# A change to a kernel

A Trainium2 kernel in raw Bass. Each change is traced through the code before it is run; then its result is given, and at the end why.

## The inputs

From the reference program:

~~~python
D_MODEL = 1024
BATCH = 1
SEQ = 2048
DEPTH = 1
CTX_LEN = 256
GRID_W = 64
D_MIX = D_MODEL
D_MLSTM = D_MIX // 2
D_HYENA = D_MIX - D_MLSTM
MLSTM_HEADS = 4
MLSTM_HEAD_DIM = D_MLSTM // MLSTM_HEADS
MLSTM_CHUNK = 64
N_GATES = 4 * MLSTM_HEADS
SHORT_CONV = 3
HYENA_ORDER = 2
FILTER_BANDS = 8
FILTER_EMB = 1 + 2 * FILTER_BANDS
FILTER_HIDDEN = 64
DECAY_TARGET = 1e-2
FAST_DECAY_PCT = 0.3
SLOW_DECAY_PCT = 1.5
MIN_DECAY = math.log(DECAY_TARGET) / SLOW_DECAY_PCT
MAX_DECAY = math.log(DECAY_TARGET) / FAST_DECAY_PCT
RMS_EPS = 1e-6
SPLIT_SIZES = [2 * D_MLSTM, D_MLSTM, D_MLSTM, D_MLSTM, N_GATES, (HYENA_ORDER + 1) * D_HYENA, D_HYENA]
D_IN = sum(SPLIT_SIZES)
kernel_name = "hybrid_mlstm_hyena_prefix_dit"
~~~

The reference program's inputs, by name, type and shape:

~~~text
x: float32 [1, 2048, 1024]
c: float32 [1, 1024]
ctx: float32 [1, 256, 1024]
c_ctx: float32 [1024]
w_mod: float32 [1, 1024, 3072]
b_mod: float32 [1, 3072]
pre_gain: float32 [1, 1024]
post_gain: float32 [1, 1024]
w_in: float32 [1, 1024, 4624]
b_gates: float32 [1, 16]
conv_qk_w: float32 [1, 3, 1024]
conv_qk_b: float32 [1, 1024]
mh_gain: float32 [1, 512]
hy_conv_w: float32 [1, 3, 1536]
hy_conv_b: float32 [1, 1536]
filt_w1: float32 [1, 17, 64]
filt_b1: float32 [1, 64]
filt_freq: float32 [1, 2, 64]
filt_w2: float32 [1, 64, 64]
filt_b2: float32 [1, 64]
filt_w3: float32 [1, 64, 1024]
filt_bias: float32 [1, 2, 512]
w_out: float32 [1, 1024, 1024]
~~~

## The kernel

This version passes the check below. Parts that the changes do not touch are left out, as marked.

~~~python
from collections import namedtuple
from contextlib import ExitStack
import math
import numpy as np
import concourse.bass as bass
from concourse import mybir
from concourse.alu_op_type import AluOpType as ALU
ACT = mybir.ActivationFunctionType
AX = mybir.AxisListType
F32 = mybir.dt.float32
F32R = mybir.dt.float32r
P = 128
D = 1024
KD = D // P
T_LAT, T_CTX = 2048, 256
T_ALL = T_CTX + T_LAT
NT_CTX, NT_LAT = T_CTX // P, T_LAT // P
# ... lines 18 to 21 left out
CH = 512
EPS = 1e-6
SLOT = 256
N_SLOTS = 18
TILE = 512
HID = 64
HALF_T = T_LAT // 2
# ... lines 29 to 32 left out
N2 = 16
# ... lines 34 to 36 left out
NQ = K1 // 4
def sem_maker(nc, ctx):
    return lambda name: ctx.enter_context(nc.semaphore(name))
def mem_makers(nc, ctx):
    sb = lambda name, shape, dt=F32: ctx.enter_context(nc.sbuf_tensor(name, shape, dt))
    ps = lambda name, shape, dt=F32: ctx.enter_context(nc.psum_tensor(name, shape, dt))
# ... lines 43 to 45 left out
def wait_count(engine, sem, g, per, const):
    if not isinstance(g, int):
        engine.wait_ge(sem, g * per + const)
    elif per * g + const > 0:
        engine.wait_ge(sem, per * g + const)
# ... lines 51 to 74 left out
def project(nc, d, s, svec, hidden):
    with ExitStack() as ctx:
        sb, ps = mem_makers(nc, ctx)
        sem = sem_maker(nc, ctx)
# ... lines 79 to 82 left out
        stage = sb("stage", [P, 3, KD, SLOT])
# ... lines 84 to 92 left out
        feats = second[0:2 * 17, 0:HALF_T]
# ... lines 94 to 111 left out
        ones = spare[:, 0:P]
# ... lines 113 to 122 left out
        rows = [work[:, 0:D], work[:, D:2 * D]] + \
            [stage[:, 2, :, :].rearrange("p k n -> p (k n)")[:, i * D:(i + 1) * D] for i in range(2)]
        bank = [ps(f"bank{i}", [P, TILE]) for i in range(8)]
# ... lines 126 to 459 left out
        def _(act):
            act.wait_ge(small_loaded, 16 * 6)
            act.activation(svec[:, :, :], cvec[:, :, :], ACT.Silu).then_inc(svec_ready, 1)
            def square(j):
                act.wait_ge(x_loaded[row_of(j)], 16 * rows_before(j))
                act.activation(h_lo[:, :, bass.ts(j, P)], rows[row_of(j)].rearrange("p (k t) -> p k t", k=KD),
                               ACT.Square, accum_out=sumsq[:, j:j + 1]).then_inc(ssq_ready, 1)
# ... lines 467 to 589 left out
            def sines(layer):
                for j in range(2):
                    cut = slice(j * TILE, (j + 1) * TILE)
# ... lines 593 to 611 left out
        def _(pool):
            def root(j):
                pool.wait_ge(ssq_ready, j + 1)
                pool.tensor_tensor(rstd[:, j:j + 1], sumsq[:, j:j + 1], power[:, 1:2], ALU.add)\
                    .then_inc(eps_added, 1)
                pool.wait_ge(eps_added, j + 1)
                pool.tensor_tensor(rstd[:, j:j + 1], rstd[:, j:j + 1], power[:, 0:1], ALU.pow)\
                    .then_inc(rstd_ready, 1)
            def low(j):
# ... lines 621 to 640 left out
        def _(dve):
# ... lines 642 to 694 left out
            for n in range(K_TILES + 1):
# ... lines 696 to 699 left out
                if n:
                    m, _, width = k_tile(n - 1)
# ... lines 702 to 716 left out
            def scan_rows():
                row = lambda t, dr, back=False: t[:, dr, ::-1] if back else t[:, dr, :]
# ... lines 719 to 765 left out
            def finish_gate():
                dve.wait_ge(bias_in, 32)
                for c in range(2):
                    cut = slice(c * TILE, (c + 1) * TILE)
# ... lines 770 to 795 left out
            def reduced(layer):
                if layer == 0:
                    dve.wait_ge(cols_out, 16)
                for step in range(6):
                    for j in range(2):
                        cut = slice(j * TILE, (j + 1) * TILE)
# ... lines 802 to 825 left out
def mixer(nc, d, s, out):
    with ExitStack() as ctx:
        sb, ps = mem_makers(nc, ctx)
        sem = sem_maker(nc, ctx)
# ... lines 830 to 866 left out
        root = sb("root_o", [P, 2])
# ... lines 868 to 923 left out
        squared = sem("squared_o")
# ... lines 925 to 941 left out
        def _(sp):
# ... lines 943 to 969 left out
            def load_rows(n):
                b, t = n % 2, lat(n)
                for dr in range(2):
                    src = s["rows"][dr].rearrange("(h c) t -> c h t", h=HEADS)
# ... lines 974 to 1034 left out
        def _(pool):
# ... lines 1036 to 1099 left out
        def _(pe):
# ... lines 1101 to 1143 left out
            def out_part(ks):
                for c in range(2):
                    o, cut = acc[c][:, :], slice(c * TILE, (c + 1) * TILE)
# ... lines 1147 to 1200 left out
        def _(act):
            act.wait_ge(cols_in, 16)
            def weigh_forward(c):
# ... lines 1204 to 1206 left out
                for hd in range(HEADS):
                    ins = act.activation(kw[:, c % 2, 0, hd, :], psK[c % 2][:, hd, :], ACT.Copy,
                                         scale=column(0, 1, c, hd))
# ... lines 1210 to 1266 left out
            def high_hyena(n):
# ... lines 1268 to 1270 left out
                act.copy(y_hi[:, HEADS:KD, :], yh[:, n % 2]).then_inc(yh_hi, 1)
            def high_mlstm(n):
# ... lines 1273 to 1275 left out
                act.copy(y_hi[:, 0:HEADS, :], psY[:, :, :]).then_inc(ym_hi, 1)
# ... lines 1277 to 1296 left out
        def _(dve):
# ... lines 1298 to 1319 left out
            def low_wo(k):
                dve.wait_ge(wo_high, k + 1)
                dve.scalar_tensor_tensor(w_lo[:, k, :], stage_w[:, k, :], gains[:, k:k + 1],
                                         w_hi[:, k, :].bitcast(F32), ALU.mult, ALU.subtract).then_inc(wo_low_m, 1)
# ... lines 1324 to 1343 left out
            def heads_out(n):
# ... lines 1345 to 1352 left out
                dve.scalar_tensor_tensor(dn, size, -1.0, floor, ALU.mult, ALU.max).then_inc(den_step, 1)
# ... lines 1354 to 1358 left out
                dve.tensor_tensor(h.rearrange("p (a b) v -> p a b v", a=2), psN[:, 0, :, :, 0:DH],
                                  dn[:, 0].unsqueeze(3).to_broadcast([P, 2, 2, DH]), ALU.mult).then_inc(h_step, 1)
# ... lines 1361 to 1365 left out
            def products(n):
                dve.wait_ge(s_ready, n + 1)
                dve.wait_ge(e_ready, 2 * n + 2)
                if n:
                    dve.wait_ge(num_ready, n)
                for dr in range(2):
                    ins = dve.tensor_tensor(pm[:, dr], psS[:, :, :], E[:, dr], ALU.mult)
                ins.then_inc(p_ready, 1)
# ... lines 1374 to 1389 left out
            def gate_out(n):
# ... lines 1391 to 1395 left out
                for c in range(2):
                    cut = slice(c * TILE, (c + 1) * TILE)
                    dve.wait_ge(squared, 2 * n + c + 1)
                    dve.tensor_tensor(z[:, b, cut], acc[c][:, :], gate[:, cut], ALU.mult).then_inc(z_ready, 1)
# ... lines 1400 to 1421 left out
                    gate_out(n - 2)
                if n >= 2:
                    residual(n - 2)
GROUPS = CH // P
# ... lines 1426 to 1473 stand in the diff
    places, free, counts = {}, dict(earlier), {"act": 0, "dve": 0}
    for i, tile in enumerate(tiles):
        e, bank = taker(tile), (start + i) % BANKS
        counts[e] += 1
# ... lines 1478 to 1501 stand in the diff
        total = sb("total", [P, P])
        H = sb("H", [P, 2, NQ, P])
        spectrum = sb("spectrum", [P, NQ, P])
        xin = sb("xin", [P, T_LAT])
        x2 = sb("x2", [P, T_LAT])
        zh = sb("zh", [P, T_LAT])
        nat = sb("nat", [P, N2, P])
        x1 = sb("x1", [P, N2, P])
        B = sb("B", [P, NQ, 8, N2])
# ... lines 1511 to 1521 stand in the diff
        const_set = sem("const_set_h")
        group_in = sem("group_in")
# ... lines 1524 to 1531 stand in the diff
        f_scaled = sem("f_scaled")
        f_ready = sem("f_ready")
        gated = sem("gated_h")
        y_out = sem("y_out_h")
        block = ctx.enter_context(nc.Block())
# ... lines 1537 to 1543 stand in the diff
            else:
                wait_count(engine, summed, g, len(GROUP), len(PROLOGUE) + place(g, tile).nth)
            return place(g, tile).bank
        def wait_taken(engine, g, tile, groups_ago=0):
            if tile[0] == "P":
                at = IN_PROLOGUE[tile]
                engine.wait_ge(taken[at.taken_by], at.count)
                return
            at = IN_GROUP[tile] if groups_ago else place(g, tile)
            e = at.taken_by
            wait_count(engine, taken[e], g, TAKEN[e], FIRST[e] + at.count - groups_ago * TAKEN[e])
        def wait_all_taken(engine, g, u, stage, tiles):
            for t in (tiles - 2, tiles - 1):
                wait_taken(engine, g, (u, stage, t))
        def wait_bank(g, tile):
            at = place(g, tile)
            if at.before:
                e, n = at.before
                if tile[0] == "P":
                    nc.tensor.wait_ge(taken[e], n)
                else:
                    wait_count(nc.tensor, taken[e], g, TAKEN[e], FIRST[e] + n)
            return at.bank
# ... lines 1567 to 1573 stand in the diff
                sp.dma_start(xin[:, :], s["hy"][block_row]).then_inc(x_in, 16)
            def load_gates(g):
                sp.dma_start(x2[:, :], s["hy"][g + 2 * GROUPS]).then_inc(gates_in, 16)
                sp.dma_start(zh[:, :], s["zh"][g]).then_inc(gates_in, 16)
            load_group(0)
            sp.dma_start(ident[:, :], d["ident"]).then_inc(start_in, 16)
# ... lines 1580 to 1586 stand in the diff
            load_gates(0)
            def spread_spectrum(g, u):
                for t in range(Q_TILES):
                    wait_taken(sp, g, (u, "f_inner", t))
                    for part in range(2):
                        src = spectrum[part * HALF_P:(part + 1) * HALF_P, 4 * t:4 * t + 4, :]
                        for half in range(2):
# ... lines 1594 to 1628 stand in the diff
                dst = by_k1[wait_bank(g, tile)]
                for i in range(2):
                    mm = pe.matmul(dst[:, i, :, :].rearrange("p a q -> p (a q)"), src[:, 2 * t + i, :], outer[:, :],
                                   start=True, stop=True)
                mm.then_inc(summed, 1)
            def turn_x(g, u):
                for t in range(F_TILES):
                    dst = by_four[wait_bank(g, (u, "turn", t))]
                    for i in range(4):
                        mm = pe.transpose(dst[:, i, :], xin[:, 4 * t + i:T_LAT:N2], ident[:, :])
                    mm.then_inc(summed, 1)
            def to_rows(g, tile, src, t):
                dst = by_four[wait_bank(g, tile)]
# ... lines 1642 to 1686 stand in the diff
                            wait_taken(pe, g, (0, "back", t // 2))
                        elif isinstance(g, int) and g == 0:
                            wait_taken(pe, g, ("P", "turn", t // 2))
                        else:
                            wait_taken(pe, g, (1, "turn", t // 2), 1)
                    outer_tile(g, (o, "x_outer", t), nat, t)
                if more:
                    wait_count(pe, x_in, g, 32, 32 + 16 * o)
                    turn_x(g, o)
                wait_all_taken(pe, g, o, "x_outer", S_TILES)
# ... lines 1697 to 1727 stand in the diff
                        for r in range(2):
                            dst = by_four[wait_bank(g, (o, "back_rows", 2 * t + r))]
                            for i in range(4):
                                mm = pe.transpose(dst[0:K1, i, :], Bi[:, N2 * r + 4 * t + i, :, :].rearrange("c q j -> c (q j)"),
                                                  ident[:, :])
                            mm.then_inc(summed, 1)
                    if t:
                        n2 = 4 * (t - 1)
                        wait_taken(pe, g, (o, "back_rows", 2 * t - 1))
                        dst = by_four[wait_bank(g, (o, "back", t - 1))]
# ... lines 1738 to 1741 left out
                                               start=(r == 0), stop=(r == 1))
                        else:
                            for i in range(4):
                                for r in range(2):
# ... lines 1746 to 1760 stand in the diff
        def _(act):
# ... lines 1762 to 1776 stand in the diff
                    take(g, (u, "turn", t), dst[:, 4 * t:4 * t + 4])
# ... lines 1778 to 1817 stand in the diff
                src = by_four[wait_filled(dve, g, tile)]
                dve.tensor_copy(dst, src).then_inc(taken["dve"], 1)
            def take_outer(g, u, stage, dst):
                for t in range(1, S_TILES, 2):
                    src = by_k1[wait_filled(dve, g, (u, stage, t))]
                    dve.tensor_copy(outer_view(dst, t), src).then_inc(taken["dve"], 1)
# ... lines 1824 to 1888 stand in the diff
                    for t in (F_TILES - 2, F_TILES - 1):
                        wait_taken(dve, g, (0, "turn", t))
                for t in range(F_TILES):
                    tile = by_four[wait_filled(dve, g, (o, "back", t))]
                    if o:
                        y = x2[:, :].rearrange("p (t n) -> p n t", n=N2)[:, 4 * t:4 * t + 4, :]
                        ins = dve.tensor_tensor(y, tile, y, ALU.mult)
# ... lines 1896 to 1910 stand in the diff
        "hy": (3 * GROUPS, P, T_LAT),
        "ozh": (2, NT_LAT, P, CH), "zh": (GROUPS, P, T_LAT), "rows": (2, HEADS * NT, P), "small": (2, 4, HEADS * NT),
        "gate": (1, D), "cols": (P, 6 * HC),
        "y": (NT_LAT, P, GROUPS, P),
    }
    s = {k: nc.dram_tensor(f"s_{k}", v, F32).ap() for k, v in scratch.items()}
    with ExitStack() as ctx:
        svec = ctx.enter_context(nc.sbuf_tensor("svec", [P, KD, 2], F32))
        with nc.sbuf_tensor("hidden", [P, HALF_T], F32) as hidden:
# ... lines 1920 to 1926 left out
def dft_tables():
# ... lines 1928 to 1931 left out
    fwd = np.zeros((NQ, 4, 2, N2, 4, 2, N2))
    inv = np.zeros((NQ, 4, 2, N2, 4, 2, N2))
    for q in range(NQ):
        for j in range(4):
            a = -2 * np.pi * (n2[:, None] * (NQ * j + q + 0.5) / N + n2[:, None] * k2 / N2)
            c, z = np.cos(a), np.sin(a)
            fwd[q, j, 0, :, j, 0, :], fwd[q, j, 1, :, j, 0, :] = c, -z
            fwd[q, j, 0, :, j, 1, :], fwd[q, j, 1, :, j, 1, :] = z, c
# ... lines 1940 to 1953 stand in the diff
    f = np.float32
    pos = np.arange(T_LAT, dtype=f)
    bands = np.arange(1, 9, dtype=f)
    ang = f(2.0 * math.pi / T_LAT) * pos[:, None] * bands[None, :]
    feats = np.concatenate([(pos / f(T_LAT))[:, None], np.sin(ang), np.cos(ang)], -1).astype(f)
    lo, hi = math.log(1e-2) / 1.5, math.log(1e-2) / 0.3
    rates = np.abs(np.linspace(lo, hi, CH, dtype=f))
# ... lines 1961 to 1967 stand in the diff
    out[:w.shape[0], :w.shape[1]] = w
    out[w.shape[0]:, w.shape[1]:] = w
    return out
def lay_out(a):
# ... lines 1972 to 1980 left out
    for kind in range(4):
        at = slice(32 * kind, 32 * kind + HEADS)
        w_gate[:, :, at] = g[:, kind * HEADS:(kind + 1) * HEADS].reshape(KD, P, HEADS).transpose(1, 0, 2)
        gbias[at, 0] = a["b_gates"][0, kind * HEADS:(kind + 1) * HEADS]
    wm = a["w_mod"][0].reshape(KD, P, 3 * D // SLOT, SLOT).transpose(2, 1, 0, 3)
# ... lines 1986 to 1995 stand in the diff
    before = row[:, None] <= row[None, :]
    far = np.float32(1e30)
    out = {
# ... lines 1999 to 2026 left out
~~~

## The check

Each version is built for the chip and then run in the instruction-level simulator with its race detector on. The run must end, and the outputs must be finite and agree with the reference within bounds. A version can fail by a data race, a semaphore race, a deadlock, NaN or inf, wrong values, a read of memory that it has not written, or a refusal by the build. The simulator fills memory that was never written with NaN and refuses most reads of bytes that still belong to an earlier tile. The race detector takes semaphore waits and drains, with what follows from them, as order. Queue order serves between TensorE's matmuls and transposes, except in the row-tile case below; on another engine it does not order a compute instruction's write after an earlier compute instruction's read, whatever the distance. It also counts as data races, when nothing orders them, two engines on one PSUM bank and 32-partition quadrant, reads included; two matmuls from different row tiles of one tiling mode into one bank and quadrant; and two Pool instructions in which different Q7 cores both read or both write the same 16 partitions, the cores being counted from each operand's start partition. A wait on an engine's compute instruction covers its earlier compute instructions. Most reads of SBUF or PSUM bytes last written under another tensor's name are refused, padding included.

## Change 1, to the kernel above

~~~diff
--- before.py
+++ after.py
@@ -1426,48 +1426,60 @@
 S_TILES = N2 // 2
 Q_TILES = NQ // 4
 F_TILES = N2 // 4
+W_TILES = N2 // 2
 HALF_P = P // 2
-NORM_AFTER = 2
+NORM_AFTER = 4
 BANKS = 8
-def filter_start(u):
-    return [(u, "in_time", t) for t in range(F_TILES)]
+def inner_pairs(u, norm):
+    tiles = []
+    for t in range(Q_TILES):
+        tiles += [(u, "inverse", t)] if u != "P" else []
+        tiles += [(u, "f_inner", t)]
+        tiles += [(u, "norm", norm)] if norm is not None and t == NORM_AFTER else []
+    return tiles
 def filter_outer_tiles(u):
     return [(u, "f_outer", t) for t in range(S_TILES)]
-def filter_inner_tiles(u):
+def inner_and_outer(o):
     tiles = []
-    for t in range(Q_TILES + 1):
-        tiles += [(u, "f_rows", t)] if t < Q_TILES else []
-        tiles += [(u, "f_inner", t - 1)] if t else []
+    for t in range(Q_TILES):
+        tiles += [(o, "x_inner", t)]
+        tiles += filter_outer_tiles(o)[S_TILES * t // (Q_TILES - 1):S_TILES * (t + 1) // (Q_TILES - 1)]
     return tiles
+def in_time_tiles(u):
+    return [(u, "in_time", t) for t in range(W_TILES)]
+def filter_rows_tiles(u):
+    return [(u, "f_rows", t) for t in range(Q_TILES)]
 def prologue_tiles():
     turn = [("P", "turn", t) for t in range(F_TILES)]
-    return filter_start("P") + turn + [("P", "norm", 0)] + filter_outer_tiles("P") + filter_inner_tiles("P")
-def unit_tiles(o, more):
+    start = in_time_tiles("P") + turn + [("P", "norm", 0)] + filter_outer_tiles("P") + [("P", "norm", 1)]
+    return start + filter_rows_tiles("P") + inner_pairs("P", None)
+def unit_tiles(o, ahead):
+    more = ahead or o == 0
     tiles = [(o, "x_outer", t) for t in range(S_TILES)]
     tiles += [(o, "turn", t) for t in range(F_TILES)] if more else []
     tiles += [(o, "x_rows", t) for t in range(Q_TILES)]
-    tiles += filter_start(o) if more else []
-    for t in range(Q_TILES + 1):
-        tiles += [(o, "x_inner", t)] if t < Q_TILES else []
-        tiles += [(o, "inverse", t - 1)] if t else []
-        tiles += [(o, "norm", 0)] if more and t == NORM_AFTER else []
-    tiles += filter_outer_tiles(o) if more else []
+    if more:
+        tiles += inner_and_outer(o) + filter_rows_tiles(o)
+        tiles += in_time_tiles(o) if ahead and o == 0 else []
+        tiles += inner_pairs(o, 0 if ahead else None)
+    else:
+        tiles += [(o, "x_inner", t) for t in range(Q_TILES)]
+        tiles += [(o, "inverse", t) for t in range(Q_TILES)]
     for t in range(F_TILES + 1):
         tiles += [(o, "back_rows", 2 * t + r) for r in range(2)] if t < F_TILES else []
         tiles += [(o, "back", t - 1)] if t else []
-    return tiles + (filter_inner_tiles(o) if more else [])
+    return tiles
 def taker(tile):
     _, stage, t = tile
-    if stage in ("in_time", "x_inner", "back", "f_inner"):
+    if stage in ("in_time", "x_inner", "back"):
         return "dve"
-    if stage in ("x_outer", "f_outer", "turn", "x_rows") and t % 2:
+    if stage in ("x_outer", "turn", "x_rows", "f_inner") and t % 2:
         return "dve"
     return "act"
 Place = namedtuple("Place", "nth bank taken_by count before")
 PROLOGUE = prologue_tiles()
 GROUP = unit_tiles(0, True) + unit_tiles(1, True)
-TAIL = unit_tiles(0, True) + unit_tiles(1, False)
-POSITIONS = -(-len(GROUP) // BANKS) * BANKS
+TAIL = unit_tiles(0, False) + unit_tiles(1, False)
 TAKEN = {e: sum(taker(tile) == e for tile in GROUP) for e in ("act", "dve")}
 FIRST = {e: sum(taker(tile) == e for tile in PROLOGUE) for e in ("act", "dve")}
 def placed(tiles, start, earlier):
@@ -1478,24 +1490,27 @@
         places[tile] = Place(i + 1, bank, e, counts[e], free.get(bank))
         free[bank] = (e, counts[e])
     return places, {bank: (e, n - counts[e]) for bank, (e, n) in free.items()}
-IN_PROLOGUE, LEFT = placed(PROLOGUE, len(GROUP) - len(PROLOGUE), {})
-IN_GROUP, LEFT_BY_GROUP = placed(GROUP, 0, LEFT)
-IN_TAIL, _ = placed(TAIL, 0, LEFT)
-assert LEFT == LEFT_BY_GROUP
+IN_PROLOGUE, LEFT = placed(PROLOGUE, -len(PROLOGUE), {})
+IN_FIRST, LEFT_BY_GROUP = placed(GROUP, 0, LEFT)
+IN_GROUP, _ = placed(GROUP, 0, LEFT_BY_GROUP)
+IN_TAIL, _ = placed(TAIL, 0, LEFT_BY_GROUP)
 def hyena(nc, d, s, hidden):
     with ExitStack() as ctx:
         sb, ps = mem_makers(nc, ctx)
         sem = sem_maker(nc, ctx)
-        tables = sb("tables", [P, 3, NQ, P])
+        tables = sb("tables", [P, 2, NQ, P])
         outer = sb("outer", [P, 2 * K1])
         back = sb("back", [K1, 2, P])
         ident = sb("ident_h", [P, P])
         ones = sb("ones_h", [P, P])
         guard = sb("guard_h", [P, 1])
-        w3 = sb("w3", [P, 2, 2, P])
+        layer = sb("layer", [P, 2, HALF_T], F32R)
+        w3 = sb("w3", [P, 2 * P])
+        w3_hi = sb("w3_hi", [P, 2 * P], F32R)
+        w3_lo = sb("w3_lo", [P, 2 * P], F32R)
         fb = sb("fb", [P, 2, P])
         window = sb("window", [P, N2, P])
-        f = sb("f", [P, N2, P])
+        f = sb("f", [P, 2, N2, P])
         Bf = sb("Bf", [P, NQ, 8, N2])
         A2f = sb("A2f", [P, NQ, P])
         sums = sb("sums", [P, P])
@@ -1511,11 +1526,14 @@
         Bi = B[:, :, :, :].rearrange("p q a n -> p (q a n)").rearrange("p (m q j) -> p m q j", q=NQ, j=4)
         A2 = sb("A2", [P, NQ, P])
         Ai = sb("Ai", [K1, 2, N2, P])
-        prod = sb("prod", [P, 2, 2, 4, P])
-        sqr = Bf[:, :, :, :].rearrange("p q a n -> p (q a n)")[:, 0:N2 * P].rearrange("p (n c) -> p n c", n=N2)
+        prod = sb("prod", [P, NQ, P])
+        crossed = hidden[:, :].rearrange("p (b q c) -> p b q c", b=2, q=4)
+        def squares_in(buffer):
+            return buffer[:, :, :, :].rearrange("p q a n -> p (q a n)")[:, 0:N2 * P].rearrange("p (n c) -> p n c", n=N2)
         bank = [ps(f"bank_h{i}", [P, TILE]) for i in range(BANKS)]
         by_four = [b[:, :].rearrange("p (b n) -> p b n", b=4) for b in bank]
         by_k1 = [b[:, 0:4 * K1].rearrange("p (b a q) -> p b a q", b=2, a=8) for b in bank]
+        by_order = [b[:, :].rearrange("p (n o c) -> p n o c", n=2, o=2) for b in bank]
         start_in = sem("start_in")
         filter_in = sem("filter_in")
         const_in = sem("const_in_h")
@@ -1524,8 +1542,13 @@
         x_in = sem("x_in")
         gates_in = sem("gates_in")
         spread_in = [sem(f"spread_in{t}") for t in range(Q_TILES)]
+        layer_hi = sem("layer_hi")
+        layer_lo = sem("layer_lo")
+        w3_high = sem("w3_high")
+        w3_low = sem("w3_low")
         summed = sem("tile_summed")
         taken = {"act": sem("taken_act"), "dve": sem("taken_dve")}
+        added = sem("prod_added")
         squared = sem("squared")
         n2_summed = sem("n2_summed")
         scale_ready = sem("scale_ready")
@@ -1537,7 +1560,9 @@
         def place(g, tile):
             if tile[0] == "P":
                 return IN_PROLOGUE[tile]
-            return IN_TAIL[tile] if isinstance(g, int) and g == GROUPS - 1 else IN_GROUP[tile]
+            if not isinstance(g, int):
+                return IN_GROUP[tile]
+            return IN_FIRST[tile] if g == 0 else IN_TAIL[tile]
         def wait_filled(engine, g, tile):
             if tile[0] == "P":
                 engine.wait_ge(summed, IN_PROLOGUE[tile].nth)
@@ -1567,7 +1592,7 @@
         @block.sync
         def _(sp):
             def load_group(g):
-                sp.dma_start(w3[:, :, :, :], d["fw3"][g]).then_inc(group_in, 16)
+                sp.dma_start(w3[:, :], d["fw3"][g]).then_inc(group_in, 16)
                 sp.dma_start(window[:, :, :], d["window"][g]).then_inc(group_in, 16)
                 sp.dma_start(fb[P // 2:P // 2 + 1, :, :], d["fbias"][g]).then_inc(group_in, 16)
             def load_x(block_row):
@@ -1580,7 +1605,7 @@
             load_x(0)
             sp.dma_start(outer[:, :], d["outer"].rearrange("p a k -> p (a k)")).then_inc(start_in, 16)
             sp.dma_start(tables[:, 0, :, :], d["tables"][:, 0]).then_inc(filter_in, 16)
-            for dst, src in ((tables[:, 1:3, :, :], d["tables"][:, 1:3]), (back[:, :, :], d["back"])):
+            for dst, src in ((tables[:, 1, :, :], d["tables"][:, 1]), (back[:, :, :], d["back"])):
                 sp.dma_start(dst, src).then_inc(const_in, 16)
             wait_filled(sp, 0, ("P", "turn", F_TILES - 1))
             load_x(GROUPS)
@@ -1594,35 +1619,45 @@
                             sp.dma_start(H[half * HALF_P:(half + 1) * HALF_P, part, 4 * t:4 * t + 4, :], src)\
                               .then_inc(spread_in[t], 16)
             spread_spectrum(0, "P")
-            def body(g, last):
-                if not last:
+            def body(g, ahead):
+                if ahead:
                     wait_filled(sp, g, (0, "turn", F_TILES - 1))
                     load_x(g + 1)
                     wait_count(sp, f_ready, g, 2, 2)
                     load_group(g + 1)
                 spread_spectrum(g, 0)
-                if not last:
+                if ahead:
                     wait_filled(sp, g, (1, "turn", F_TILES - 1))
                     load_x(g + (GROUPS + 1))
+                    spread_spectrum(g, 1)
                 wait_taken(sp, g, (1, "back", F_TILES - 1))
                 sp.dma_start(s["y"][:, :, g, :].rearrange("c p t -> p c t"),
                              x2[:, :].rearrange("p (c t) -> p c t", t=P)).then_inc(y_out, 16)
-                if not last:
-                    spread_spectrum(g, 1)
                 wait_count(sp, y_out, g, 16, 16)
-                if not last:
+                if ahead:
                     load_gates(g + 1)
-            body(0, False)
+            body(0, True)
             with sp.Fori(1, GROUPS - 1) as g:
-                body(g, False)
-            body(GROUPS - 1, True)
+                body(g, True)
+            body(GROUPS - 1, False)
         @block.gpsimd
         def _(pool):
             pool.memset(ones[:, :], 1.0).then_inc(const_set, 1)
             pool.memset(guard[:, :], EPS).then_inc(const_set, 1)
-            with pool.Fori(0, GROUPS) as g:
-                pool.wait_ge(gates_in, 32 * g + 32)
+            def add_crossed(g, o):
+                for t in range(Q_TILES):
+                    wait_taken(pool, g, (o, "x_inner", t))
+                    cut = prod[:, 4 * t:4 * t + 4, :]
+                    pool.tensor_tensor(cut, cut, crossed[:, t % 2], ALU.add).then_inc(added, 1)
+            def body(g):
+                add_crossed(g, 0)
+                wait_count(pool, gates_in, g, 32, 32)
                 pool.tensor_tensor(x2[:, :], x2[:, :], zh[:, :], ALU.mult).then_inc(gated, 1)
+                add_crossed(g, 1)
+            body(0)
+            with pool.Fori(1, GROUPS - 1) as g:
+                body(g)
+            body(GROUPS - 1)
         @block.tensor
         def _(pe):
             def outer_tile(g, tile, src, t):
@@ -1642,45 +1677,55 @@
                 for i in range(4):
                     mm = pe.transpose(dst[:, i, :], src[:, 4 * t + i, :, :].rearrange("p a n -> p (a n)"), ident[:, :])
                 mm.then_inc(summed, 1)
-            def in_time(g, u, o):
-                for t in range(F_TILES):
-                    dst = by_four[wait_bank(g, (u, "in_time", t))]
-                    for i in range(2):
-                        mm = pe.matmul(dst[:, 2 * i:2 * i + 2, :], hidden[:, 2 * t + i:HALF_T:N2 // 2],
-                                       w3[:, o, :, :].rearrange("k e c -> k (e c)"), start=True, stop=True)
+            def in_time(g, u):
+                for t in range(W_TILES):
+                    dst = bank[wait_bank(g, (u, "in_time", t))]
+                    cut = slice(t * P, (t + 1) * P)
+                    for e in range(2):
+                        to, high = dst[:, e * 2 * P:(e + 1) * 2 * P], slice(e * HALF_P, (e + 1) * HALF_P)
+                        pe.matmul(to, layer[:, e, cut], w3_hi[:, :], start=True, stop=False)
+                        mm = pe.matmul(to, layer[high, e, cut], w3_lo[high, :], start=False, stop=True)
                     mm.then_inc(summed, 1)
-            def norm(g, u, unit):
+            def norm(g, u, order, unit):
                 wait_count(pe, n2_summed, g, 2, unit + 1)
-                pe.matmul(bank[wait_bank(g, (u, "norm", 0))][:, 0:P], ones[:, :], sums[:, :],
+                pe.matmul(bank[wait_bank(g, (u, "norm", order))][:, 0:P], ones[:, :], sums[:, :],
                           start=True, stop=True).then_inc(summed, 1)
-            def filter_outer(g, u, unit):
-                wait_count(pe, f_ready, g, 2, unit + 1)
-                for t in range(S_TILES):
-                    outer_tile(g, (u, "f_outer", t), f, t)
-            def filter_inner(g, u):
+            def filter_rows(g, u):
                 wait_all_taken(pe, g, u, "f_outer", S_TILES)
-                for t in range(Q_TILES + 1):
-                    if t < Q_TILES:
-                        to_rows(g, (u, "f_rows", t), Bf, t)
-                    if t:
-                        wait_taken(pe, g, (u, "f_rows", t - 1))
-                        dst = by_four[wait_bank(g, (u, "f_inner", t - 1))]
-                        for i in range(4):
-                            q = 4 * (t - 1) + i
-                            mm = pe.matmul(dst[:, i, :], tables[:, 0, q, :], A2f[:, q, :], start=True, stop=True)
-                        mm.then_inc(summed, 1)
+                for t in range(Q_TILES):
+                    to_rows(g, (u, "f_rows", t), Bf, t)
+            def inner_tile(g, u, stage, rows, src, t):
+                wait_taken(pe, g, (u, rows, t))
+                dst = by_four[wait_bank(g, (u, stage, t))]
+                for i in range(4):
+                    mm = pe.matmul(dst[:, i, :], tables[:, 0, 4 * t + i, :], src[:, 4 * t + i, :], start=True, stop=True)
+                mm.then_inc(summed, 1)
             pe.wait_ge(const_set, 2)
-            pe.wait_ge(group_in, 48)
-            in_time(0, "P", 0)
+            pe.wait_ge(layer_lo, 2)
+            pe.wait_ge(w3_low, 1)
+            in_time(0, "P")
             pe.wait_ge(start_in, 32)
             pe.wait_ge(x_in, 16)
             turn_x(0, "P")
-            norm(0, "P", 0)
-            filter_outer(0, "P", 0)
+            norm(0, "P", 0, 0)
+            pe.wait_ge(f_ready, 1)
+            for t in range(S_TILES):
+                outer_tile(0, ("P", "f_outer", t), f[:, 0], t)
+            norm(0, "P", 1, 1)
+            filter_rows(0, "P")
             pe.wait_ge(filter_in, 16)
-            filter_inner(0, "P")
+            for t in range(Q_TILES):
+                inner_tile(0, "P", "f_inner", "f_rows", A2f, t)
             pe.wait_ge(const_in, 32)
-            def unit(g, o, more):
+            def inverse(g, o, t):
+                wait_count(pe, added, g, 2 * Q_TILES, o * Q_TILES + t + 1)
+                dst = by_four[wait_bank(g, (o, "inverse", t))]
+                for i in range(4):
+                    q = 4 * t + i
+                    mm = pe.matmul(dst[:, i, :], prod[:, q, :], tables[:, 1, q, :], start=True, stop=True)
+                mm.then_inc(summed, 1)
+            def unit(g, o, ahead):
+                more = ahead or o == 0
                 for t in range(S_TILES):
                     if t % 2 == 0:
                         if o:
@@ -1697,31 +1742,27 @@
                 for t in range(Q_TILES):
                     to_rows(g, (o, "x_rows", t), B, t)
                 if more:
-                    wait_count(pe, group_in, g, 48, 48 + 48 * o)
-                    in_time(g, o, 1 - o)
-                def inverse(t):
-                    wait_taken(pe, g, (o, "x_inner", t))
-                    dst = by_four[wait_bank(g, (o, "inverse", t))]
-                    for i in range(4):
-                        q = 4 * t + i
-                        for part in range(2):
-                            mm = pe.matmul(dst[:, i, :], prod[:, t % 2, part, i, :], tables[:, 1 + part, q, :],
-                                           start=(part == 0), stop=(part == 1))
-                    mm.then_inc(summed, 1)
-                for t in range(Q_TILES):
-                    wait_taken(pe, g, (o, "x_rows", t))
-                    dst = by_four[wait_bank(g, (o, "x_inner", t))]
-                    for i in range(4):
-                        mm = pe.matmul(dst[:, i, :], tables[:, 0, 4 * t + i, :], A2[:, 4 * t + i, :],
-                                       start=True, stop=True)
-                    mm.then_inc(summed, 1)
-                    if t:
-                        inverse(t - 1)
-                    if more and t == NORM_AFTER:
-                        norm(g, o, o + 1)
-                inverse(Q_TILES - 1)
-                if more:
-                    filter_outer(g, o, o + 1)
+                    for _, stage, t in inner_and_outer(o):
+                        if stage == "x_inner":
+                            inner_tile(g, o, "x_inner", "x_rows", A2, t)
+                        else:
+                            if t == 0:
+                                wait_count(pe, f_ready, g, 2, o + 2)
+                            outer_tile(g, (o, "f_outer", t), f[:, 1 - o], t)
+                    filter_rows(g, o)
+                    if ahead and o == 0:
+                        wait_count(pe, w3_low, g, 1, 2)
+                        in_time(g, o)
+                    for t in range(Q_TILES):
+                        inverse(g, o, t)
+                        inner_tile(g, o, "f_inner", "f_rows", A2f, t)
+                        if ahead and t == NORM_AFTER:
+                            norm(g, o, 0, o + 2)
+                else:
+                    for t in range(Q_TILES):
+                        inner_tile(g, o, "x_inner", "x_rows", A2, t)
+                    for t in range(Q_TILES):
+                        inverse(g, o, t)
                 wait_taken(pe, g, (o, "inverse", Q_TILES - 1))
                 for t in range(F_TILES + 1):
                     if t < F_TILES:
@@ -1746,15 +1787,13 @@
                                     mm = pe.matmul(dst[:, i, :], Ai[:, r, n2 + i, :], back[:, r, :],
                                                    start=(r == 0), stop=(r == 1))
                         mm.then_inc(summed, 1)
-                if more:
-                    filter_inner(g, o)
-            def body(g, last):
-                unit(g, 0, True)
-                unit(g, 1, not last)
-            body(0, False)
+            def body(g, ahead):
+                unit(g, 0, ahead)
+                unit(g, 1, ahead)
+            body(0, True)
             with pe.Fori(1, GROUPS - 1) as g:
-                body(g, False)
-            body(GROUPS - 1, True)
+                body(g, True)
+            body(GROUPS - 1, False)
         def outer_view(dst, t):
             return dst[:, :, :, 2 * t:2 * t + 2].rearrange("p q a n -> p n a q")
         @block.scalar
@@ -1762,15 +1801,18 @@
             def take(g, tile, dst, rows=P):
                 src = by_four[wait_filled(act, g, tile)]
                 act.copy(dst, src[0:rows]).then_inc(taken["act"], 1)
-            def take_outer(g, u, stage, dst):
-                for t in range(0, S_TILES, 2):
+            def take_outer(g, u, stage, dst, step):
+                for t in range(0, S_TILES, step):
                     src = by_k1[wait_filled(act, g, (u, stage, t))]
                     act.copy(outer_view(dst, t), src).then_inc(taken["act"], 1)
-            def square(g, u):
-                wait_taken(act, g, (u, "in_time", F_TILES - 1))
-                act.activation(sqr, f[:, :, :], ACT.Square).then_inc(squared, 1)
-            def root(g, u):
-                src = bank[wait_filled(act, g, (u, "norm", 0))]
+            def high_w3(g, loads):
+                wait_count(act, group_in, g, 48, 48 * loads)
+                act.copy(w3_hi[:, :], w3[:, :]).then_inc(w3_high, 1)
+            def square(g, u, order, buffer):
+                wait_taken(act, g, ("P" if u == "P" else 0, "in_time", W_TILES - 1))
+                act.activation(squares_in(buffer), f[:, order], ACT.Square).then_inc(squared, 1)
+            def root(g, u, order):
+                src = bank[wait_filled(act, g, (u, "norm", order))]
                 act.activation(total[:, :], src[:, 0:P], ACT.Sqrt, bias=guard[:, 0:1]).then_inc(taken["act"], 1)
             def take_turned(g, u, dst):
                 for t in range(0, F_TILES, 2):
@@ -1778,40 +1820,57 @@
             def take_filter_rows(g, u):
                 for t in range(Q_TILES):
                     take(g, (u, "f_rows", t), A2f[:, 4 * t:4 * t + 4])
+            def take_spectrum(g, u, t):
+                if t % 2 == 0:
+                    take(g, (u, "f_inner", t), spectrum[:, 4 * t:4 * t + 4, :])
+            for e in range(2):
+                high = slice(e * HALF_P, (e + 1) * HALF_P)
+                act.copy(layer[high, e, :], hidden[high, :]).then_inc(layer_hi, 1)
+            high_w3(0, 1)
             act.wait_ge(const_set, 2)
-            square(0, "P")
+            square(0, "P", 0, Bf)
             take_turned(0, "P", nat)
-            root(0, "P")
-            take_outer(0, "P", "f_outer", Bf)
+            square(0, "P", 1, B)
+            root(0, "P", 0)
+            take_outer(0, "P", "f_outer", Bf, 1)
+            root(0, "P", 1)
             take_filter_rows(0, "P")
-            def unit(g, o, more):
-                take_outer(g, o, "x_outer", B)
+            for t in range(Q_TILES):
+                take_spectrum(0, "P", t)
+            def take_inverse(g, o, t):
+                src = by_four[wait_filled(act, g, (o, "inverse", t))]
+                act.copy(Bi[:, :, 4 * t:4 * t + 4, :],
+                         src.rearrange("p q (m j) -> p m q j", j=4)).then_inc(taken["act"], 1)
+            def unit(g, o, ahead):
+                more = ahead or o == 0
+                take_outer(g, o, "x_outer", B, 2)
                 if more:
                     take_turned(g, o, nat if o else x1)
                 for t in range(0, Q_TILES, 2):
                     take(g, (o, "x_rows", t), A2[:, 4 * t:4 * t + 4])
                 if more:
-                    square(g, o)
+                    take_outer(g, o, "f_outer", Bf, 1)
+                    if ahead and o == 0:
+                        high_w3(g, 2)
+                    take_filter_rows(g, o)
+                if ahead:
+                    square(g, o, o, Bf)
                 for t in range(Q_TILES):
-                    src = by_four[wait_filled(act, g, (o, "inverse", t))]
-                    act.copy(Bi[:, :, 4 * t:4 * t + 4, :],
-                             src.rearrange("p q (m j) -> p m q j", j=4)).then_inc(taken["act"], 1)
-                    if more and t == NORM_AFTER - 1:
-                        root(g, o)
-                if more:
-                    take_outer(g, o, "f_outer", Bf)
+                    take_inverse(g, o, t)
+                    if more:
+                        take_spectrum(g, o, t)
+                    if ahead and t == NORM_AFTER:
+                        root(g, o, 0)
                 for t in range(F_TILES):
                     for r in range(2):
                         take(g, (o, "back_rows", 2 * t + r), Ai[:, r, 4 * t:4 * t + 4, :], K1)
-                if more:
-                    take_filter_rows(g, o)
-            def body(g, last):
-                unit(g, 0, True)
-                unit(g, 1, not last)
-            body(0, False)
+            def body(g, ahead):
+                unit(g, 0, ahead)
+                unit(g, 1, ahead)
+            body(0, True)
             with act.Fori(1, GROUPS - 1) as g:
-                body(g, False)
-            body(GROUPS - 1, True)
+                body(g, True)
+            body(GROUPS - 1, False)
         @block.vector
         def _(dve):
             def take(g, tile, dst):
@@ -1824,65 +1883,85 @@
             def take_turned(g, u, dst):
                 for t in range(1, F_TILES, 2):
                     take(g, (u, "turn", t), dst[:, 4 * t:4 * t + 4])
+            def low_w3(g, loads):
+                wait_count(dve, w3_high, g, 1, loads)
+                dve.tensor_tensor(w3_lo[:, :], w3[:, :], w3_hi[:, :].bitcast(F32), ALU.subtract).then_inc(w3_low, 1)
             def weigh(g, u, loads):
                 wait_count(dve, group_in, g, 48, 48 * loads)
-                for t in range(F_TILES):
-                    src = by_four[wait_filled(dve, g, (u, "in_time", t))]
-                    dve.tensor_tensor(f[:, 4 * t:4 * t + 4, :], src, window[:, 4 * t:4 * t + 4, :],
+                for t in range(W_TILES):
+                    src = by_order[wait_filled(dve, g, (u, "in_time", t))]
+                    at = slice(2 * t, 2 * t + 2)
+                    dve.tensor_tensor(f[:, :, at, :].rearrange("p o n c -> p n o c"), src,
+                                      window[:, at, :].unsqueeze(2).to_broadcast([P, 2, 2, P]),
                                       ALU.mult).then_inc(taken["dve"], 1)
-            def sum_squares(g, unit):
+            def sum_squares(g, unit, buffer):
                 wait_count(dve, squared, g, 2, unit + 1)
-                dve.tensor_reduce(sums[:, :], sqr.rearrange("p n c -> p c n"), AX.X, ALU.add).then_inc(n2_summed, 1)
-            def invert(g, u):
-                wait_taken(dve, g, (u, "norm", 0))
+                dve.tensor_reduce(sums[:, :], squares_in(buffer).rearrange("p n c -> p c n"), AX.X, ALU.add)\
+                   .then_inc(n2_summed, 1)
+            def invert(g, u, order):
+                wait_taken(dve, g, (u, "norm", order))
                 dve.reciprocal(total[:, :], total[:, :]).then_inc(scale_ready, 1)
-            def scale(g, unit, half):
-                if half == 0:
-                    wait_count(dve, scale_ready, g, 2, unit + 1)
-                cut = slice(half * N2 // 2, (half + 1) * N2 // 2)
-                ins = dve.tensor_tensor(f[:, cut, :], f[:, cut, :],
-                                        total[:, :].unsqueeze(1).to_broadcast([P, N2 // 2, P]), ALU.mult)
-                if half == 0:
-                    ins.then_inc(f_scaled, 1)
-            def add_bias(g, unit, o):
+            def scale(g, order, unit):
+                wait_count(dve, scale_ready, g, 2, unit + 1)
+                for half in range(2):
+                    cut = f[:, order, half * N2 // 2:(half + 1) * N2 // 2, :]
+                    ins = dve.tensor_tensor(cut, cut, total[:, :].unsqueeze(1).to_broadcast([P, N2 // 2, P]), ALU.mult)
+                    if half == 0:
+                        ins.then_inc(f_scaled, 1)
                 wait_count(dve, f_scaled, g, 2, unit + 1)
-                dve.tensor_tensor(f[P // 2:P // 2 + 1, 0, :], f[P // 2:P // 2 + 1, 0, :],
-                                  fb[P // 2:P // 2 + 1, o, :], ALU.add).then_inc(f_ready, 1)
-            def take_spectrum(g, u):
-                for t in range(Q_TILES):
-                    take(g, (u, "f_inner", t), spectrum[:, 4 * t:4 * t + 4, :])
+                row = f[P // 2:P // 2 + 1, order, 0, :]
+                dve.tensor_tensor(row, row, fb[P // 2:P // 2 + 1, order, :], ALU.add).then_inc(f_ready, 1)
+            def take_spectrum(g, u, t):
+                take(g, (u, "f_inner", t), spectrum[:, 4 * t:4 * t + 4, :])
+            dve.wait_ge(layer_hi, 2)
+            for e in range(2):
+                high, low = (slice(h * HALF_P, (h + 1) * HALF_P) for h in (e, 1 - e))
+                dve.tensor_tensor(layer[low, e, :], hidden[high, :], layer[high, e, :].bitcast(F32), ALU.subtract)\
+                   .then_inc(layer_lo, 1)
+            low_w3(0, 1)
             weigh(0, "P", 1)
             take_turned(0, "P", nat)
-            sum_squares(0, 0)
-            invert(0, "P")
+            sum_squares(0, 0, Bf)
+            invert(0, "P", 0)
             scale(0, 0, 0)
-            scale(0, 0, 1)
-            add_bias(0, 0, 0)
-            take_outer(0, "P", "f_outer", Bf)
-            take_spectrum(0, "P")
-            def unit(g, o, more):
+            sum_squares(0, 1, B)
+            invert(0, "P", 1)
+            scale(0, 1, 1)
+            for t in range(1, Q_TILES, 2):
+                take_spectrum(0, "P", t)
+            def products(g, o, t):
+                wait_count(dve, spread_in[t], g, 2 * 64, 64 * (o + 1))
+                if t >= 2:
+                    wait_count(dve, added, g, 2 * Q_TILES, o * Q_TILES + t - 1)
+                src, at = by_four[wait_filled(dve, g, (o, "x_inner", t))], slice(4 * t, 4 * t + 4)
+                re, im = slice(0, HALF_P), slice(HALF_P, P)
+                dve.tensor_tensor(prod[:, at, :], src, H[:, 0, at, :], ALU.mult)
+                dve.tensor_tensor(crossed[im, t % 2], src[re], H[re, 1, at, :], ALU.mult)
+                dve.scalar_tensor_tensor(crossed[re, t % 2], src[im], -1.0, H[im, 1, at, :], ALU.mult, ALU.mult)\
+                   .then_inc(taken["dve"], 1)
+            def unit(g, o, ahead):
+                more = ahead or o == 0
                 take_outer(g, o, "x_outer", B)
                 if more:
                     take_turned(g, o, nat if o else x1)
                 for t in range(1, Q_TILES, 2):
                     take(g, (o, "x_rows", t), A2[:, 4 * t:4 * t + 4])
+                for t in range(Q_TILES):
+                    products(g, o, t)
+                if ahead:
+                    if o == 0:
+                        low_w3(g, 2)
+                        weigh(g, 0, 2)
+                    sum_squares(g, o + 2, Bf)
                 if more:
-                    weigh(g, o, 1 + o)
-                for t in range(Q_TILES):
-                    wait_count(dve, spread_in[t], g, 2 * 64, 64 * (o + 1))
-                    tile = by_four[wait_filled(dve, g, (o, "x_inner", t))]
-                    for part in range(2):
-                        ins = dve.tensor_tensor(prod[:, t % 2, part], tile, H[:, part, 4 * t:4 * t + 4, :], ALU.mult)
-                    ins.then_inc(taken["dve"], 1)
-                    if more and t == NORM_AFTER - 1:
-                        sum_squares(g, o + 1)
-                    if more and t == Q_TILES - 3:
-                        invert(g, o)
-                    if more and t >= Q_TILES - 2:
-                        scale(g, o + 1, t - (Q_TILES - 2))
+                    take_spectrum(g, o, 1)
+                    take_spectrum(g, o, 3)
+                if ahead:
+                    invert(g, o, 0)
                 if more:
-                    add_bias(g, o + 1, 1 - o)
-                    take_outer(g, o, "f_outer", Bf)
+                    take_spectrum(g, o, 5)
+                if ahead:
+                    scale(g, o, o + 2)
                 if o:
                     wait_count(dve, gated, g, 1, 1)
                 else:
@@ -1896,15 +1975,13 @@
                     else:
                         ins = dve.tensor_tensor(nat[:, 4 * t:4 * t + 4, :], tile, x1[:, 4 * t:4 * t + 4, :], ALU.mult)
                     ins.then_inc(taken["dve"], 1)
-                if more:
-                    take_spectrum(g, o)
-            def body(g, last):
-                unit(g, 0, True)
-                unit(g, 1, not last)
-            body(0, False)
+            def body(g, ahead):
+                unit(g, 0, ahead)
+                unit(g, 1, ahead)
+            body(0, True)
             with dve.Fori(1, GROUPS - 1) as g:
-                body(g, False)
-            body(GROUPS - 1, True)
+                body(g, True)
+            body(GROUPS - 1, False)
 def build(nc, d, out, stages=("project", "hyena", "output")):
     scratch = {
         "gates": (P, T_ALL), "k": (NT, P, HEADS, P), "q": (NT_LAT, P, HEADS, P), "v": (NT, P, CH),
@@ -1940,14 +2017,12 @@
             c, z = c.T, -z.T
             inv[q, j, 0, :, j, 0, :], inv[q, j, 1, :, j, 0, :] = c, -z
             inv[q, j, 0, :, j, 1, :], inv[q, j, 1, :, j, 1, :] = z, c
-    turned = np.empty_like(inv)
-    turned[:, :, 0], turned[:, :, 1] = inv[:, :, 1], -inv[:, :, 0]
     fwd = fwd.transpose(0, 2, 1, 3, 5, 4, 6).reshape(NQ, P, P)
-    inv, turned = [a.transpose(0, 2, 1, 3, 5, 6, 4).reshape(NQ, P, P) for a in (inv, turned)]
+    inv = inv.transpose(0, 2, 1, 3, 5, 6, 4).reshape(NQ, P, P)
     ang = 2 * np.pi * np.outer(k1 + 0.5, n1 + N1 // 3) / N1
     back = np.stack([np.cos(ang), -np.sin(ang)], 1) * (2.0 / N)
     back = back.reshape(4, NQ, 2, P).transpose(1, 0, 2, 3).reshape(K1, 2, P)
-    tables = np.stack([fwd, inv, turned], 0).transpose(2, 0, 1, 3)
+    tables = np.stack([fwd, inv], 0).transpose(2, 0, 1, 3)
     f = lambda a: np.ascontiguousarray(a.astype(np.float32))
     return f(outer), f(tables), f(back)
 def filter_tables():
@@ -1961,7 +2036,7 @@
     offset = np.abs(pos - T_LAT // 2) / f(T_LAT / 2)
     window = np.exp(-offset[:, None] * rates).astype(f)
     window = window.reshape(P, N2, 4, P).transpose(2, 0, 1, 3)
-    feats = feats.T.reshape(17, P, N2 // 2, 2).transpose(3, 0, 1, 2).reshape(2 * 17, T_LAT // 2)
+    feats = feats.T.reshape(17, P, N2 // 2, 2).transpose(3, 0, 2, 1).reshape(2 * 17, T_LAT // 2)
     return np.ascontiguousarray(feats), np.ascontiguousarray(window)
 def two_blocks(w):
     out = np.zeros((2 * w.shape[0], 2 * w.shape[1]), np.float32)
@@ -1986,10 +2061,8 @@
     taps = np.concatenate([a["conv_qk_w"][0][:, CH:], a["conv_qk_w"][0][:, :CH], a["hy_conv_w"][0]], 1)
     bias = np.concatenate([a["conv_qk_b"][0][CH:], a["conv_qk_b"][0][:CH], a["hy_conv_b"][0]])
     coef = np.concatenate([taps, bias[None]], 0).reshape(4, 20, P).transpose(2, 1, 0)
-    w3 = np.zeros((GROUPS, 2, HID, 2, 2, P), np.float32)
-    for e in range(2):
-        w3[:, e, :, :, e] = a["filt_w3"][0].reshape(HID, 2, GROUPS, P).transpose(2, 0, 1, 3)
-    w3 = w3.reshape(GROUPS, P, 2, 2, P)
+    w3 = a["filt_w3"][0].reshape(HID, 2, GROUPS, P).transpose(2, 0, 1, 3).reshape(GROUPS, HID, 2 * P)
+    w3 = np.concatenate([w3, w3], 1)
     outer, tables, back = dft_tables()
     feats, window = filter_tables()
     row = np.arange(P)
~~~

### Trace

1. The hunks, in order.
- Tile lists: `W_TILES` = 8, `NORM_AFTER` = 4, new PSUM tile order; `f_outer` all to ACT, `f_inner` split by parity.
- `IN_FIRST` added, bank assert dropped.
- SBUF: `tables` and `w3` shrink; `layer`, `w3_hi`, `w3_lo` (F32R) are new; `f` doubles; `prod` grows; `crossed` aliases `hidden`.
- Semaphores `layer_hi`, `layer_lo`, `w3_high`, `w3_low`, `added`.
- SP: loads reshaped, `spread_spectrum(g, 1)` moved up. Pool: `add_crossed`.
- PE: split-precision `in_time`, single-matmul `inverse`, new unit order.
- ACT and DVE: high/low copies, squares into `Bf` or `B`, new `products` and `scale`.
- Host: `turned` removed, `feats` and `w3` re-laid.

2. Sizes. `K1` is left out. DVE takes `f_inner` 1, 3, 5 and the tables use `N1 // 3`, which fits `K1` = 96, `NQ` = 24, `Q_TILES` = 6. `GROUPS` = 4.

3. Does SBUF hold it? Words per partition: tables 6144, outer 192, back 256, ident 128, ones 128, guard 1, layer 2048, three w3 768, fb 256, window 2048, f 4096, Bf 3072, A2f 3072, sums 128, total 128, H 6144, spectrum 3072, xin/x2/zh 6144, nat/x1 4096, B 3072, A2 3072, Ai 4096, prod 3072, hidden 1024, svec 16. The total is 56,273 words = 225,092 bytes. The old total is 2,304 words less, 215,876 bytes. The Trainium skill, "SBUF — State Buffer", gives 224 KiB active and about 208 KiB (212,992) once the descriptor scratch is reserved. The passing version already exceeds 212,992, so that figure is not the limit here. Against 229,376 the new total leaves 4,284 bytes. Lines 1920 to 1926 are left out; a refusal for space stays possible but does not follow from the printed lines.

4. Do issue orders match the tile lists? PE prologue: in_time, turn, norm 0, f_outer, norm 1, f_rows, f_inner, as in `prologue_tiles`. ACT in a unit: even x_outer, turn, x_rows, then f_outer, f_rows, inverse t with even f_inner, norm after t = 4, back_rows. DVE: odd x_outer, turn, x_rows, then x_inner 0 to 5, in_time, f_inner 1, 3, 5, back. Both follow `unit_tiles`. Group 0 takes its bank history from `LEFT`, groups 1 to 3 from `LEFT_BY_GROUP`, so `wait_bank` names the true previous taker.

5. Counts. The prologue raises `squared`, `n2_summed`, `scale_ready` and `f_ready` to 2, and each ahead unit adds 1. `norm(g, o, 0, o + 2)` waits 2g + o + 3: 3 and 4 at g = 0, 7 and 8 at g = 2. PE waits `f_ready` 2g + o + 2 before f_outer; at g = 3, o = 0 that is 8, the final value. `x_in` at g = 3 needs 128 = 32 + 3 × 32. `w3_low` g + 2 follows `high_w3(g, 2)`, whose `group_in` 48g + 96 comes from `load_group(g + 1)`. Every value is reached.

6. Can `load_group(g + 1)` overwrite `w3`, `window` or `fb` too early? It waits `f_ready` 2g + 2, raised by the order-1 bias add on DVE. That covers the earlier `weigh` and `low_w3`, and `low_w3` waited `w3_high` for ACT's read. Rewrites of `w3_hi` and `w3_lo` come after waits on `summed` later than the previous `in_time`.

7. `crossed` over `hidden`: same tensor, 2 × 4 × 128 = 1024 columns. ACT's reads of `hidden` are ordered by `dve.wait_ge(layer_hi, 2)`. DVE's own reads raise `layer_lo`, PE waits it, and DVE waits `summed` before `products`. Slot t % 2 at t ≥ 2 waits `added` 6o + t − 1, Pool's add of tile t − 2. For t = 0 and 1 the previous unit's `inverse` waited all six adds. Pool's operands all start at partition 0, so each core keeps its own partitions.

8. `H`, `spectrum`, `Bf`, `total`. `spread_spectrum` waits f_inner t taken; f_inner t follows `inverse` t, which waited `added`, which waited the `products` read of `H`. That `products` had waited `spread_in[t]`, so the rewrite of `spectrum` is ordered too. `square` overwrites `Bf` after ACT's `wait_filled` on f_rows; the next f_outer copies follow `root`, hence `sum_squares`. `root` rewrites `total` after PE's `f_ready` wait. These chains hold.

9. Values. `prod` = [re·Hre; im·Hre], `crossed[im]` = re·Him, `crossed[re]` = −im·Him, which is what `turned` (inv[1], −inv[0]) supplied. The new `feats` puts column t × 128 + p in half e, so n2 = 2t + e, matching `by_order`. With `w3` doubled along rows, the two matmuls give hi·w_hi + lo·w_hi + hi·w_lo. The `start=True` at e = 1 clears bits of a finished group only. The two SBUF inputs of the `layer` subtraction start on one partition, and `products` has one PSUM input per instruction.

10. Which array tiles do the `in_time` matmuls use? For tile t, `dst = bank[wait_bank(...)]` is one bank, and four matmuls run:
- e = 0: `layer[:, 0, cut]`, 128 rows, columns 0 to 255;
- e = 0: `layer[high, 0, cut]`, `w3_lo[high, :]`, partitions 0 to 63, same columns;
- e = 1: 128 rows, columns 256 to 511;
- e = 1: partitions 64 to 127, 64 rows, columns 256 to 511.

The Trainium skill, "TensorE: Matmul & The Clock Gate", takes the row position from the operands' SBUF start partition, so the second and fourth matmuls are row tiles 0 and 64 of the same 64-row mode. Each has 128 stationary columns and writes all four quadrants of that bank. No wait or drain stands between them; only the fourth carries `then_inc(summed, 1)`, and `wait_bank` runs once before the first. The Trainium skill, "PSUM — Partial Sum Buffer", warns that different row tiles cannot use one bank at once, that software must synchronise them, and that disjoint columns do not help. Does the full-array matmul in between order them? It is neither a wait nor a drain, and the check excludes queue order across row tiles. The pair is unordered.

11. Weighing. The pair of step 10 stands in `in_time(0, "P")` at t = 0, PE's first work in `hyena`, and recurs on every tile and schedule. The space question of step 3 would come earlier but depends on an unseen limit. A pass needs the tiling change at the third matmul to count as order. The forecast is a PSUM bank conflict between row tiles 0 and 64, reported as a data race.

Verdict before the run: it fails with a data race (chance of passing: 24 in 100).

### Result

The version failed with a data race.

~~~text
PsumBankConflict: PSUM bank conflict (core 0): PE WRITE(bank_h6) and the earlier PE WRITE(bank_h6) both use PSUM bank 6, partitions 0-31, and nothing orders them: the earlier instruction is PE instruction #4104 and engine PE is only synchronized with PE instructions through #4102. PSUM collision: two Tensor Engine matmuls from different row tiles (stationary operands at SBUF partitions 0 and 64, tiling mode 64x128) write the same PSUM bank quadrant (partitions 0-127 and 0-127) without ordering. The PE array runs different row tiles of one tiling mode concurrently; on trn2 this is NRT error 1004 (PSUM_COLLISION) at 4 or more fp32 columns per matmul and silently wrong sums at 1-2 columns.
Prior Instruction I-6053 :  PE Matmult out=[dt.float32@bank_h6_set:[[512, 128], [1, 256]]] in=[dt.float32r@w3_lo_set:[[256, 64], [1, 256]], dt.float32r@layer_set:[[2048, 64], [1, 128]]] start_tensor_calc=False stop_tensor_calc=True tile_size=(64, 128) tile_position=(0, 0) 
Current Instruction I-6055 :  PE Matmult out=[dt.float32@bank_h6_set+256:[[512, 128], [1, 256]]] in=[dt.float32r@w3_lo_set+16384:[[256, 64], [1, 256]], dt.float32r@layer_set+132096:[[2048, 64], [1, 128]]] start_tensor_calc=False stop_tensor_calc=True tile_size=(64, 128) tile_position=(64, 0)  update:S[tile_summed]++1
~~~

## Trying a fix

Step 10 found it: the two `w3_lo[high, :]` matmuls of `in_time`, positions (0, 0) and (64, 0), write `bank_h6` with nothing ordering them past #4102. A repair must put both on one row tile; `w3_lo` already holds its rows twice, so the full 128 rows serve.

~~~diff
--- before.py
+++ after.py
@@ -1683,7 +1683,7 @@
                     cut = slice(t * P, (t + 1) * P)
                     for e in range(2):
-                        to, high = dst[:, e * 2 * P:(e + 1) * 2 * P], slice(e * HALF_P, (e + 1) * HALF_P)
+                        to = dst[:, e * 2 * P:(e + 1) * 2 * P]
                         pe.matmul(to, layer[:, e, cut], w3_hi[:, :], start=True, stop=False)
-                        mm = pe.matmul(to, layer[high, e, cut], w3_lo[high, :], start=False, stop=True)
+                        mm = pe.matmul(to, layer[:, e, cut], w3_lo[:, :], start=False, stop=True)
                     mm.then_inc(summed, 1)
             def norm(g, u, order, unit):
~~~

All four matmuls of an `in_time` tile now use the whole array, so no two row tiles meet in a bank. The sum gains only lo·w_lo, the missing term of the full product; both halves of `layer` and `w3_lo` are written and waited for. No count or space total moves. The risk is a fault later in the new order of `hyena`, such as a race over `Bf`, `f` or `crossed`, that this one hid; the chains recounted there hold. Chance of passing: 76 in 100.

The patched version passed the check.

The run confirms the patch in the simulator; the patched version was not run on a chip. It cures the fault and adds no wait: no `in_time` matmul uses a partial row tile any more. The change keeps its split precision and schedule, and the sum gains lo·w_lo. The forecast's "the chains recounted there hold" is too wide: steps 7 and 8 recount `crossed` and `Bf`, and none is recounted for `f`. "A repair must put both on one row tile" is too strict: a wait between the two matmuls, or separate banks for them, would also remove the conflict.

## Why change 1 failed

The rule is in the message and in the Trainium skill, "PSUM — Partial Sum Buffer": different row tiles may not write one bank and quadrant at once, and software must order them. Before the change `in_time` read all 128 partitions of `hidden` and `w3`, so queue order served.

That page reports error 1004 at four or more fp32 columns, and these write 256; whether the intervening matmul separates the pair on silicon is not run.

The trace in hindsight. The forecast was right. Step 10 decided it and holds: the message shows that the full-array matmul in between gives no order.

Step 3's sums recount to 56,273 words and a growth of 2,304, on step 2's inferred `K1` = 96, whose line is left out. Its space doubt is settled: the version built and ran.

Step 11's "at t = 0" is borne out by the operands: `layer_set` has no offset in I-6053 and 132096 = 64 × 2048 + 1024 in I-6055, so `cut` starts at column 0 in both halves.

The patched version changes only `in_time` and passed, which supports steps 4 to 9 in the simulator. No second fault showed.

To carry over. When a change slices matmul operands to part of the partitions, list each matmul's start partition and output bank. Two of one tile size at different row positions into one bank and quadrant need a wait or drain between them, separate banks or quadrants, different tile sizes, or operands recast to one row position, as the patch did. Under this check, disjoint columns or a full-array matmul in between do not serve instead.
